# A change to a kernel

A Trainium2 kernel in raw Bass. Each change is traced through the code before it is run; then its result is given, and at the end why.

## The inputs

From the reference program:

~~~python
D_MODEL = 1024
BATCH = 1
SEQ = 2048
DEPTH = 1
CHUNK = 64
N_META = 16
Q_BLOCK = 128
MIX_WIDTH = D_MODEL
EPS = 1e-6
NEG = -1e30
DA_HEADS = 4
DA_WIDTH = MIX_WIDTH // 2
DA_V_DIM = DA_WIDTH // DA_HEADS
DA_HEAD_DIM = DA_V_DIM // 2
DA_QK = DA_HEADS * 2 * DA_HEAD_DIM
MLA_HEADS = 4
MLA_WIDTH = MIX_WIDTH - DA_WIDTH
MLA_V = MLA_WIDTH // MLA_HEADS
MLA_NOPE = 128
MLA_ROPE = 64
MLA_Q_RANK = D_MODEL // 4
MLA_KV_RANK = D_MODEL // 8
ROPE_THETA = 10000.0
IN_SIZES = (DA_QK, DA_QK, DA_WIDTH, MLA_Q_RANK, MLA_KV_RANK, MLA_ROPE)
IN_WIDTH = sum(IN_SIZES)
IN_SPLITS = tuple(int(s) for s in np.cumsum(IN_SIZES)[:-1])
D_FF = 4 * D_MODEL
kernel_name = "hymba_diffattn_mla_sandwich_block"
_drawn_inputs = setup_inputs
def setup_inputs(seed: int = 0) -> dict:
    key = jax.random.key(seed)
    ks = jax.random.split(key, 24)
    f32 = jnp.float32
    def nrm(k, shape, scale):
        return jax.random.normal(k, shape, f32) * scale
    def gain(k, shape):
        return 1.0 + 0.02 * jax.random.normal(k, shape, f32)
    return {
        "x": nrm(ks[0], (BATCH, SEQ, D_MODEL), 1.0),
        "meta_tokens": nrm(ks[1], (N_META, D_MODEL), 1.0),
        "g_attn_pre": gain(ks[2], (DEPTH, D_MODEL)),
        "w_in": nrm(ks[3], (DEPTH, D_MODEL, IN_WIDTH), D_MODEL ** -0.5),
        "da_lambda_q1": nrm(ks[4], (DEPTH, DA_HEAD_DIM), 0.1),
        "da_lambda_k1": nrm(ks[5], (DEPTH, DA_HEAD_DIM), 0.1),
        "da_lambda_q2": nrm(ks[6], (DEPTH, DA_HEAD_DIM), 0.1),
        "da_lambda_k2": nrm(ks[7], (DEPTH, DA_HEAD_DIM), 0.1),
        "g_da_sub": gain(ks[8], (DEPTH, DA_V_DIM)),
        "g_mla_q": gain(ks[9], (DEPTH, MLA_Q_RANK)),
        "w_mla_q_up": nrm(ks[10], (DEPTH, MLA_Q_RANK, MLA_HEADS * (MLA_NOPE + MLA_ROPE)), MLA_Q_RANK ** -0.5),
        "g_mla_kv": gain(ks[11], (DEPTH, MLA_KV_RANK)),
        "w_mla_kv_up": nrm(ks[12], (DEPTH, MLA_KV_RANK, MLA_HEADS * (MLA_NOPE + MLA_V)), MLA_KV_RANK ** -0.5),
        "w_o": nrm(ks[13], (DEPTH, MIX_WIDTH, D_MODEL), MIX_WIDTH ** -0.5),
        "g_attn_post": gain(ks[14], (DEPTH, D_MODEL)),
        "g_mlp_pre": gain(ks[15], (DEPTH, D_MODEL)),
        "w_ff1": nrm(ks[16], (DEPTH, D_MODEL, D_FF), D_MODEL ** -0.5),
        "w_ff2": nrm(ks[17], (DEPTH, D_FF, D_MODEL), D_FF ** -0.5),
        "g_mlp_post": gain(ks[18], (DEPTH, D_MODEL)),
    }
def setup_inputs(seed=0):
    import zlib
    import numpy as np
    out = dict(_drawn_inputs(seed))
    spreads = {}
    factors = {'g_da_sub': 26.389,
     'g_mla_q': 8.0,
     'g_mla_kv': 8.0,
     'g_attn_post': 10.396,
     'g_mlp_pre': 38.593,
     'g_mlp_post': 62.882,
     'da_lambda_k1': 4.626,
     'da_lambda_q2': 4.882}
    for name, (base, spread) in spreads.items():
        noise = np.random.default_rng([zlib.crc32(name.encode()), seed]).standard_normal(out[name].shape)
        drawn = base * np.exp(spread * noise) if base else spread * noise
        out[name] = __import__('jax').numpy.asarray(drawn.astype(out[name].dtype))
    for name, factor in factors.items():
        out[name] = (out[name] * factor).astype(out[name].dtype)
    return out
~~~

## The kernel

This version passes the check below. Parts that the changes do not touch are left out, as marked.

~~~python
import math
from contextlib import ExitStack
import numpy as np
import concourse.bass as bass
from concourse import mybir
F32 = mybir.dt.float32
F32R = mybir.dt.float32r
ALU = mybir.AluOpType
ACT = mybir.ActivationFunctionType
AX = mybir.AxisListType
P = 128
D = 1024
# ... lines 13 to 16 left out
NT = SEQ // P
KD = D // P
# ... lines 19 to 21 left out
DA_H, DA_HD, DA_V = 4, 64, 128
MLA_H, NOPE, ROPE, MLA_V = 4, 128, 64, 128
# ... lines 24 to 32 left out
LP = 2176
# ... lines 34 to 37 left out
ds = bass.ds
def f32(ap):
    return ap.bitcast(F32)
def hold(engine, sem, value):
    engine.wait_ge(sem, value)
    engine.nop(nofuse=True)
def flat(ap):
    return ap.rearrange("a p n -> p (a n)")
def aligned(nc, ctx, name, shape, dt=F32, side="left"):
    n = math.prod(shape[1:])
    tile = ctx.enter_context(nc.sbuf_tensor(name, [shape[0], n + -n % (P if n >= P else 32)], dt, side=side))[:, 0:n]
    names = ["a", "b", "c", "d"][:len(shape) - 1]
    return tile if len(names) == 1 else tile.rearrange(f"p ({' '.join(names)}) -> p {' '.join(names)}", **dict(zip(names, shape[1:])))
class Memory:
    def __init__(self, nc, ctx, used):
        self.nc, self.ctx, self.used, self.sems = nc, ctx, used, []
# ... lines 54 to 56 left out
    def sb(self, name, shape, dt=F32):
        return aligned(self.nc, self.ctx, name, shape, dt)
    def ps(self, name, cols=512):
        return self.ctx.enter_context(self.nc.psum_tensor(name, [P, cols], F32))
    def sem(self, name):
        self.sems.append(self.nc.alloc_semaphore(name))
        return self.sems[-1]
# ... lines 64 to 71 left out
        self.w_hi, self.w_lo = (mem.sb(f"w_{s}", [P, 2, KD * P], F32R) for s in ("hi", "lo"))
        self.o_hi, self.o_lo = (mem.sb(f"o_{s}", [P, L], F32R) for s in ("hi", "lo"))
# ... lines 74 to 76 left out
        for sem in self.stored:
            engine.wait_ge(sem, 32 * 2 * DA_W // P)
def in_proj(nc, io, scr, u_hi, u_lo, ident, g_col, eps, cv_w, up, shared):
    NM, NQ, FIRST, STEP = 2 * DA_W // P, len(EVEN_CHUNKS), 2, 2
# ... lines 81 to 85 left out
        mem = Memory(nc, ctx, io.used)
# ... lines 87 to 95 left out
        ps = [mem.ps(f"qk_ps{q}") for q in range(NQ - 1)] + [pt[0][:, 0:512]]
        const_loaded, eps_ready = mem.sem("ni_const_loaded"), mem.sem("ni_eps_ready")
# ... lines 98 to 103 left out
        sums_ready, hi_ready, lo_ready = (mem.sem(f"qk_{s}_ready") for s in ("sums", "hi", "lo"))
# ... lines 105 to 117 left out
                def load(n):
                    if n >= NX:
                        sp.wait_ge(xn_ready, n - NX + 1)
                    r0, rows = TILES[n]
                    sp.dma_start(xt[0:rows, n % NX, :], io.meta if n == 0 else io.x[0, r0 - META:r0 - META + rows, :]).then_inc(x_loaded[n % NX], 16)
# ... lines 123 to 194 left out
                def split(m, u):
                    act.wait_ge(w_gained, m + 1)
                    if not (isinstance(m, int) and m < FIRST):
                        act.wait_ge(sums_ready, NQ * FIRST - 1 if isinstance(m, int) and m == FIRST else NQ * (m - 1))
                    act.activation(weights(w_hi, u), w_raw[:, u], ACT.Copy).then_inc(w_hi_ready, 1)
# ... lines 200 to 254 left out
                def split(m, u):
                    dve.wait_ge(w_hi_ready, m + 1)
                    dve.tensor_tensor(weights(w_lo, u), w_raw[:, u], f32(weights(w_hi, u)), ALU.subtract).then_inc(w_lo_ready, 1)
# ... lines 258 to 302 left out
                def sums(bank, u, c0, n):
                    for k in range(KD):
                        for i, (w, a) in enumerate(((w_hi, u_hi), (w_hi, u_lo), (w_lo, u_hi))):
                            t = pe.matmul(bank[:, 0:n], weights(w, u)[:, k], a[:, k, c0:c0 + n],
                                          start=(k == 0 and i == 0), stop=(k == KD - 1 and i == 2))
                    t.then_inc(sums_ready, 1)
                def product(m, u):
                    pe.wait_ge(w_lo_ready, m + 1)
                    for q, (c0, n) in enumerate(EVEN_CHUNKS):
                        if isinstance(m, int) and m == FIRST:
                            pe.wait_ge(lo_ready, NQ * FIRST - (1 if q == 0 else 0))
                        else:
                            pe.wait_ge(lo_ready, NQ * (m - 1) + q + 1)
                        sums(ps[q], u, c0, n)
# ... lines 317 to 343 left out
        mem = Memory(nc, ctx, io.used)
# ... lines 345 to 355 left out
        ps = [mem.ps(f"cv_ps{i}") for i in range(2)]
# ... lines 357 to 360 left out
        sums_ready, ssq_ready, root_ready, rstd_ready = (mem.sem(f"cv_{s}_ready") for s in ("sums", "ssq", "root", "rstd"))
# ... lines 362 to 411 left out
                def split(g):
                    if g >= NP:
                        act.wait_ge(w_gained, 1)
                        if g < 2 * NP - 1:
                            act.wait_ge(w_read, g - NP + 1)
                        else:
                            act.wait_ge(sums_ready, N)
                    q = g % NP
                    act.activation(quarter_of(w_hi, q), cv_w[:, q * KP:(q + 1) * KP], ACT.Copy).then_inc(w_hi_ready, 1)
# ... lines 421 to 462 left out
                def split(g):
                    q = g % NP
                    dve.wait_ge(w_hi_ready, g + 1)
                    dve.tensor_tensor(quarter_of(w_lo, q), cv_w[:, q * KP:(q + 1) * KP], f32(quarter_of(w_hi, q)),
                                      ALU.subtract).then_inc(w_lo_ready, 1)
# ... lines 468 to 545 left out
    sb = lambda name, shape: aligned(nc, ctx, f"up_{name}", shape, side="right")
# ... lines 547 to 557 left out
        src = io.w_q_up[0, k * P:(k + 1) * P, :].rearrange("p (h n) -> p h n", h=MLA_H)
        to = up.q_raw[:, k]
        swapped = to[:, NQF + NR:WQ].rearrange("p (h n) -> p h n", h=MLA_H)
        for dst, part in ((to[:, 0:NQF].rearrange("p (h n) -> p h n", h=MLA_H), src[:, :, 0:NOPE]),
                          (to[:, NQF:NQF + NR].rearrange("p (h n) -> p h n", h=MLA_H), src[:, :, NOPE:NOPE + ROPE]),
                          (swapped[:, :, 0:HALF], src[:, :, NOPE + HALF:NOPE + ROPE]),
                          (swapped[:, :, HALF:ROPE], src[:, :, NOPE:NOPE + HALF])):
# ... lines 565 to 567 left out
        src = io.w_kv_up[0].rearrange("p (h n) -> p h n", h=MLA_H)
        for part in range(2):
# ... lines 570 to 572 left out
def mla_up(nc, io, scr, ident, up, ahead):
    KQ = QR // P
    NPC = SEQ // 512
    with ExitStack() as ctx:
        mem = Memory(nc, ctx, io.used)
# ... lines 578 to 591 left out
        NB = 8
        ps = [mem.ps(f"mu_ps{i}") for i in range(NB)]
# ... lines 594 to 597 left out
        sums_ready, rot_ready, fold_hi_ready = (mem.sem(f"mu_{s}_ready") for s in ("sums", "rot", "fold_hi"))
# ... lines 599 to 610 left out
        WO_AT = {jobs.index(("rope", piece, 0)): piece - 1 for piece in (1, 2)}
        takers, taken_by, outs = [], [], []
        bank, first_banks = 0, []
# ... lines 614 to 780 left out
    sb = lambda name, shape, dt: aligned(nc, ctx, f"ahead_{name}", shape, dt)
# ... lines 782 to 796 left out
    for j, src in enumerate((scr.qk_hi, scr.qk_lo)):
# ... lines 798 to 804 left out
    for j, src in enumerate((scr.qk_hi, scr.qk_lo)):
# ... lines 806 to 818 left out
        self.o_out = right(ctx, "o_out", [P, 2, 512])
# ... lines 820 to 824 left out
def attention(nc, io, scr, ident, ahead, latent):
    H = DA_H
# ... lines 827 to 829 left out
    with ExitStack() as ctx:
        mem = Memory(nc, ctx, io.used)
# ... lines 832 to 837 left out
        second, o_out = latent.second, latent.o_out
        NPT = 8
        NTB = 3
# ... lines 841 to 850 left out
        ps_t = [mem.ps(f"da_ps_t{i}") for i in range(NTB)]
# ... lines 852 to 940 left out
            return [("product" if t < tiles_of(g) else "out", b, g) + ((t,) if t < tiles_of(g) else ())
                    for b, g in groups for t in range(tiles_of(g) + 1)]
# ... lines 943 to 967 left out
        with nc.Block() as block:
# ... lines 969 to 1139 left out
            def _(pe):
# ... lines 1141 to 1167 left out
                def product(h, g, t, **at):
                    n, rows_of = kt_base[g] + t, key_cols(t)[1]
                    pe.wait_ge(copied, NKT * h + n + 1)
                    if t == 0:
                        pe.wait_ge(v_loaded[0], 32 * (h + 1))
                        if not (isinstance(h, int) and h == 0 and g == 0):
                            pe.wait_ge(o_copied, NG * h + g)
                    elif t % 4 == 1 and t > 1:
                        pe.wait_ge(v_loaded[t // 4], 16 * (h + 1))
                    c0 = P * first_tile(g, t)
                    pe.matmul(ps_o[:, c0:512], v_meta[:, :] if t == 0 else v[:, t - 1], pT[0:rows_of, n % NPT, c0:512],
                              start=t == 0, stop=t == tiles_of(g) - 1).then_inc(pv_done, 1)
                heads(pe, {"chunk": scores, "turn": turn, "product": product})
class MixStart:
    W_AHEAD, W_IN_WALK = 4, 2
    def __init__(self, nc, mem, ctx, wide, latent):
        right = lambda name, shape, dt=F32: aligned(nc, ctx, name, shape, dt, side="right")
        self.v_raw = right("ml_v_raw", [P, NT + 1, P])
        self.qs, self.o_out = latent.qs, latent.o_out
# ... lines 1187 to 1193 stand in the diff
        self.w_gained, self.w_hi_ready, self.w_lo_ready = (mem.sem(f"mo_{s}") for s in ("w_gained", "w_hi_ready", "w_lo_ready"))
        self.sq_ready, self.mean_ready, self.log_ready, self.rstd_ready, self.normed = (
            mem.sem(f"mo_y_{s}") for s in ("sq", "mean", "log", "rstd", "normed"))
# ... lines 1197 to 1203 left out
def latent_attention(nc, io, scr, ident, work, ahead, mix):
    H = MLA_H
    NG = NT // 4
    scale = MLA_SCALE
    with ExitStack() as ctx:
        mem = Memory(nc, ctx, io.used)
        keys, rope_keys = ahead.keys[:, 0::2, :], ahead.keys[:, 1::2, :]
        qs, v_raw, o_out = mix.qs, mix.v_raw, mix.o_out
# ... lines 1212 to 1217 left out
        NTB = 3
# ... lines 1219 to 1221 left out
        sq, y_rstd, ones = bias[:, 0:512], bias[:, 512:1024], bias[:, 1024:1024 + P]
# ... lines 1223 to 1230 left out
        ps_t = [mem.ps(f"ml_ps_t{i}") for i in range(NTB)]
# ... lines 1232 to 1309 left out
            return [("product" if t < tiles_of(g) else "out", b, g) + ((t,) if t < tiles_of(g) else ())
                    for b, g in groups for t in range(tiles_of(g) + 1)]
# ... lines 1312 to 1577 left out
GROUPS = (16, 16, 8, 8, 8, 8)
FF1_GROUPS = 2
KH = KD // 2
KINDS = ("p1", "p5", "p6", "p3", "p7", "p2", "p4")
# ... lines 1582 to 1593 left out
def moving_source(io, scr, g, kind):
    if kind in SUMS:
        return scr.t[g, SUMS[kind]]
    return quarter(io, scr, g, *{"p1": (0, 0), "p2": (1, 0), "p3": (1, 1)}[kind])
class Ring:
    JOBS = {2: 1, 6: 2, 10: 3, 19: 4, 23: 5}
    def __init__(self, nc, mem):
# ... lines 1601 to 1618 stand in the diff
        return self.tile[self.slot("moving", g, kind)][:, :, :]
    def load(self, sp, source, *name):
        slot = self.slot(*name)
        sp.dma_start(self.tile[slot][:, :, :], source).then_inc(self.loaded[slot], 16)
    def wait_loaded(self, engine, *name):
        engine.wait_ge(self.loaded[self.slot(*name)], 16 * self.count[name])
# ... lines 1625 to 1627 left out
    for i, place in enumerate(((0, 0), (0, 1), (1, 1))):
# ... lines 1629 to 1631 left out
    for i, (slot, kind) in enumerate(((0, "p5"), (1, "p7"))):
# ... lines 1633 to 1639 left out
    sp.dma_start(scr.t[g, SUMS["p6"]], ring.tile[2][:, :, :]).then_inc(ring.t_stored, 16)
def store_last_sum(sp, scr, ring, g):
    sp.wait_ge(ring.t_made, ring.sums_before(g) + 4)
    sp.dma_start(scr.t[g, SUMS["p4"]], ring.tile[0][:, :, :]).then_inc(ring.t_stored, 16)
# ... lines 1644 to 1659 left out
def stationary_tiles(nc, mem):
    raw = Arrays()
    raw.tile = mem.sb("st_raw", [P, 2, 2, KD, P])
    raw.loaded = [mem.sem(f"st_raw_loaded{u}") for u in range(2)]
    return raw
def load_stationary(sp, io, scr, raw, n):
    u, g = n % 2, group_of(n)
    at = n - first_of(g)
    for r in range(2):
        if g < FF1_GROUPS:
            c0 = (2 * at + r) * P
            src = io.w_ff1.rearrange("a (k p) n -> p (a k) n", p=P)[:, :, c0:c0 + P]
        else:
            m0 = KD * (g - FF1_GROUPS)
            src = scr.hid[2 * at + r, :, m0:m0 + KD, :]
# ... lines 1675 to 1686 stand in the diff
                engine.wait_ge(sem, 16 * NT // 2)
def mix_out(nc, io, scr, work, ident, ring, raw, early, mix):
    with ExitStack() as ctx:
        mem = Memory(nc, ctx, io.used)
# ... lines 1691 to 1709 stand in the diff
        x_loaded = [mem.sem(f"mo_x_loaded{u}") for u in range(2)]
        sq_ready, mean_ready, y_log_ready, y_rstd_ready, y_normed = mix.sq_ready, mix.mean_ready, mix.log_ready, mix.rstd_ready, mix.normed
        y_hi_ready, y_lo_ready, mix_ready = mix.y_hi_ready, mix.y_lo_ready, mem.sem("mo_mix_ready")
        stat_step = mem.sem("mo_stat_step")
# ... lines 1714 to 1719 stand in the diff
            with engine.Fori(2, FIRST_SUM // 2) as j:
# ... lines 1721 to 1724 left out
        FIRST_SUM = 11
        with nc.Block() as block:
            @block.sync
            def _(sp):
                def load_x(t, u):
# ... lines 1730 to 1742 stand in the diff
                for n in range(2):
                    load_stationary(sp, io, scr, raw, n)
                def body(s, u, nth, prep, post, first):
# ... lines 1746 to 1757 left out
                    if isinstance(s, int) and s == FIRST_SUM:
                        for v in range(2):
                            sp.wait_ge(u_stored[v], 16 * len(range(v, s - 2, 2)))
                        load_first_quarters(sp, io, scr, ring, 0)
# ... lines 1762 to 1774 stand in the diff
            def _(pool):
                pool.memset(ones[:, :], 1.0 / DA_V).then_inc(const_set, 1)
# ... lines 1777 to 1787 left out
            def _(act):
                act.wait_ge(const_set, 2)
                def split_w(k):
# ... lines 1791 to 1796 stand in the diff
                    act.wait_ge(stat_step, n + 1)
                    act.activation(stat[:, u, at + 1:at + 2], stat[:, u, at:at + 1], ACT.Ln, bias=eps[:, :], scale=1.0 / D).then_inc(stat_step, 1)
                    act.wait_ge(stat_step, n + 2)
                    act.activation(stat[:, u, at + 2:at + 3], stat[:, u, at + 1:at + 2], ACT.Exp, scale=-0.5).then_inc(stat_step, 1)
                def body(s, u, nth, prep, post, first):
                    if post:
                        act.wait_ge(mix_ready, s - 1)
                        rstd(ps_m[u][:, :], s, u, 0)
                    if prep:
# ... lines 1806 to 1815 stand in the diff
                    if prep:
                        act.wait_ge(mean_ready, s + 1)
                        act.activation(y_rstd[:, :], ps_r[:, :], ACT.Ln, bias=eps[:, :]).then_inc(y_log_ready, 1)
                        act.wait_ge(y_log_ready, s + 1)
                        act.activation(y_rstd[:, :], y_rstd[:, :], ACT.Exp, scale=-0.5).then_inc(y_rstd_ready, 1)
                        act.wait_ge(y_normed, s + 1)
                        act.activation(y_hi[u], y[:, u], ACT.Copy).then_inc(y_hi_ready, 1)
# ... lines 1823 to 1834 stand in the diff
                            dve.wait_ge(h_stored[u], 16 * (nth - 1))
# ... lines 1836 to 1841 left out
                        dve.tensor_tensor(h[:, u], h[:, u], xres[:, u], ALU.add).then_inc(h_ready, 1)
                    if prep:
                        dve.wait_ge(y_rstd_ready, s + 1)
                        dve.tensor_tensor(y[:, u, 0:DA_H], y[:, u, 0:DA_H], y_rstd[:, :].rearrange("p (f t) -> p f t", f=DA_H),
# ... lines 1846 to 1865 stand in the diff
                            split_w(k)
                dve.wait_ge(const_loaded, 32)
                steps(dve, body)
            @block.tensor
            def _(pe):
                pe.wait_ge(const_set, 2)
                def product(s, u, half):
                    cols = slice(512 * half, 512 * half + 512)
                    for k in range(KD):
                        if isinstance(s, int) and s == 1 and half == 0:
                            pe.wait_ge(w_lo_ready, k + 1)
                        for i, (a, w) in enumerate(((y_hi, w_hi), (y_hi, w_lo), (y_lo, w_hi))):
# ... lines 1878 to 1883 stand in the diff
                        pe.wait_ge(y_lo_ready, s)
                        if not isinstance(s, int) or s >= 3:
                            pe.wait_ge(post_ready, s - 2)
                        product(s, u, 0)
                    if prep:
                        pe.wait_ge(sq_ready, s + 1)
# ... lines 1890 to 1895 stand in the diff
                            pe.wait_ge(u_ready, s - 2)
                        for k in range(KD):
                            m = pe.transpose(ps_t[:, k * P:(k + 1) * P], hn[:, u, k * P:(k + 1) * P], ident[:, :])
                        m.then_inc(hT_ready, 1)
                steps(pe, body)
def mlp(nc, io, scr, ring, raw, early, wide):
    NFF1 = first_of(FF1_GROUPS)
    PLAIN, SUMMED = first_of(FF1_GROUPS + 1), first_of(len(GROUPS) - 1)
# ... lines 1904 to 1913 stand in the diff
        eps = mem.sb("ff_eps", [P, 1])
        sq = mem.sb("ff_sq", [P, 2, 2, 2])
        stat = mem.sb("ff_stat", [P, 2, 3, 2])
        g_post = ring.tile[0][:, 0:2, :]
# ... lines 1918 to 1929 stand in the diff
        hid_ready = mem.sem("ff_hid_ready")
        stored, added, totalled, out_added = ({s: [mem.sem(f"ff_{what}_{s}_{u}") for u in range(2)] for s in PIECES}
                                              for what in ("stored", "added", "totalled", "out_added"))
        eps_set, gain_loaded, last_loaded = (mem.sem(f"ff_{s}") for s in ("eps_set", "gain_loaded", "last_loaded"))
# ... lines 1934 to 1959 left out
        def nth(n, first=0):
# ... lines 1961 to 1982 left out
        with nc.Block() as block:
            @block.sync
            def _(sp):
# ... lines 1986 to 2021 left out
                def middle(n):
# ... lines 2023 to 2036 left out
                    if n == SUMMED + 1:
                        sp.wait_ge(mv_lo_ready, all_made)
                        sp.dma_start(g_post, io.g_mlp_post.broadcast_to([P, D]).rearrange("p (h n) -> p h n", h=2)).then_inc(gain_loaded, 16)
                        early.wait_stored(sp, early.h_stored)
                        for name in last_sum:
                            sp.wait_ge(added[name][LAST % 2], nth(LAST - GROUPS[-1], PLAIN))
# ... lines 2043 to 2049 stand in the diff
                        store("c21", n - 1)
                    if n >= 0 and n + 2 <= LAST:
# ... lines 2052 to 2099 left out
            def _(act):
                def split(kind, n):
                    if kind in ps_sum:
                        act.wait_ge(sum_made, sum_count("p3", n))
                    else:
                        act.wait_ge(raw.loaded[n % 2], 2 * nth(n))
                    if n:
# ... lines 2107 to 2113 stand in the diff
                def take(kind, n, tile, bank, taken, free=None):
                    act.wait_ge(product_done, done(kind, n))
# ... lines 2116 to 2146 left out
                    act.activation(stat[:, u, 2, r0:r1], stat[:, u, 1, r0:r1], ACT.Exp, scale=-0.5).then_inc(rstd_ready, 1)
                act.wait_ge(eps_set, 1)
# ... lines 2149 to 2162 stand in the diff
                        moving("p2", 0)
                        split("p2", 0)
# ... lines 2165 to 2199 left out
            def _(dve):
                def made_sums(n):
                    u = n % 2
                    dve.wait_ge(raw.loaded[u], 2 * nth(n))
                    if n:
                        dve.wait_ge(st_lo_ready, split_count("p7", n - 1))
                    a11, a12, a21, a22 = (raw.tile[:, u, r, KH * h:KH * h + KH] for r in range(2) for h in range(2))
                    to = {k: stationary(k, u) for k in ps_sum}
                    dve.tensor_tensor(to["p5"], a21, a22, ALU.add).then_inc(sum_made, 1)
                    dve.tensor_tensor(to["p7"], a11, a21, ALU.subtract).then_inc(sum_made, 1)
                    dve.wait_ge(sum_made, sum_count("p5", n))
                    dve.tensor_tensor(to["p6"], to["p5"], a11, ALU.subtract).then_inc(sum_made, 1)
                    dve.wait_ge(sum_made, sum_count("p6", n))
                    dve.tensor_tensor(to["p3"], a12, to["p6"], ALU.subtract).then_inc(sum_made, 1)
                def split(kind, n):
                    dve.wait_ge(st_hi_ready, split_count(kind, n))
                    dve.tensor_tensor(st_lo[kind][:, :, :], stationary(kind, n % 2), f32(st_hi[kind][:, :, :]),
                                      ALU.subtract).then_inc(st_lo_ready, 1)
                def moving(kind, g):
                    dve.wait_ge(mv_hi_ready, moving_count(kind, g))
                    dve.tensor_tensor(mv_lo[kind][:, :, :], ring.of(g, kind), f32(mv_hi[kind][:, :, :]),
                                      ALU.subtract).then_inc(mv_lo_ready, 1)
# ... lines 2222 to 2231 left out
                def add(name, n, a, b, ready):
# ... lines 2233 to 2249 left out
                def put(row):
                    for i in range(2 * row, 2 * row + 2):
                        name = LAST_ORDER[i]
                        dve.wait_ge(normed, NFIN * (LAST - SUMMED) + i + 1)
                        dve.tensor_tensor(piece[name][LAST % 2], piece[name][LAST % 2], last_h[name], ALU.add).then_inc(last_put, 1)
# ... lines 2255 to 2262 stand in the diff
                        made_sums(n + 1)
                    then("p1", n)
# ... lines 2265 to 2314 left out
            def _(pe):
                def product(kind, n, bank, start, stop):
                    pe.wait_ge(st_lo_ready, split_count(kind, n))
                    if n == first_of(group_of(n)):
                        pe.wait_ge(mv_lo_ready, moving_count(kind, group_of(n)))
                    for k in range(KH):
                        for i, (w, a) in enumerate(((st_hi, mv_hi), (st_hi, mv_lo), (st_lo, mv_hi))):
                            m = pe.matmul(bank[:, :], w[kind][:, k], a[kind][:, k], start=start and k == 0 and i == 0,
                                          stop=stop and k == KH - 1 and i == 2, skip_group_check=True)
                    m.then_inc(product_done, 1)
                def last_of_x(n):
                    pe.wait_ge(u3_taken, n + 1)
                    product("p4", n, ps_x[n % 2], False, True)
                for n in range(LAST + 1):
# ... lines 2329 to 2339 stand in the diff
                    product("p3", n, ps_w, False, True)
# ... lines 2341 to 2358 left out
def build(nc, ins, out):
    io, scr = Arrays(), Arrays()
    (io.x, io.meta, io.g_attn_pre, io.w_in, io.lam_q1, io.lam_k1, io.lam_q2, io.lam_k2, io.g_da_sub, io.g_mla_q,
     io.w_q_up, io.g_mla_kv, io.w_kv_up, io.w_o, io.g_attn_post, io.g_mlp_pre, io.w_ff1, io.w_ff2, io.g_mlp_post,
     io.ident, io.trig_tm, io.trig_fm, io.bias) = ins
    io.out, io.used = out, []
    (scr.qk_hi, scr.qk_lo, scr.c_hi, scr.c_lo, scr.v, scr.latent, scr.mq, scr.mqr, scr.w_vo, scr.yT, scr.u, scr.t, scr.hid,
     scr.acc) = (nc.dram_tensor(f"scr_{n}", s, F32).ap() for n, s in SCRATCH.items())
    with ExitStack() as ctx:
        mem = Memory(nc, ctx, io.used)
        ident = mem.sb("ident", [P, P])
        ctx.enter_context(nc.sbuf_tensor("right_edge", [P, 88], F32, side="right"))
        ahead_ctx = ctx.enter_context(ExitStack())
        with ExitStack() as up_ctx:
            up = up_weights(nc, mem, up_ctx)
            with ExitStack() as in_ctx:
                early = Memory(nc, in_ctx, io.used)
                u_hi, u_lo = (early.sb(f"u_{s}", [P, KD, LP], F32R)[:, :, U0:LP] for s in ("hi", "lo"))
# ... lines 2377 to 2382 left out
            wide = mem.sb("wide", [P, 4, LP], F32R)
            ahead = tiles_ahead(nc, mem, ahead_ctx, wide)
            mla_up(nc, io, scr, ident, up, ahead)
        with ExitStack() as mix_ctx:
# ... lines 2387 to 2391 left out
            work = aligned(nc, mix_ctx, "work", [P, DA_H, D], side="right")
            mix = MixStart(nc, mix_mem, mix_ctx, wide, latent)
# ... lines 2394 to 2399 stand in the diff
def constants():
# ... lines 2401 to 2433 left out
~~~

## The check

Each version is built for the chip and then run in the instruction-level simulator with its race detector on. The run must end, and the outputs must be finite and agree with the reference within bounds. A version can fail by a data race, a semaphore race, a deadlock, NaN or inf, wrong values, a read of memory that it has not written, or a refusal by the build. The simulator fills memory that was never written with NaN and refuses most reads of bytes that still belong to an earlier tile. The race detector takes semaphore waits and drains, with what follows from them, as order. Queue order serves between TensorE's matmuls and transposes, except in the row-tile case below; on another engine it does not order a compute instruction's write after an earlier compute instruction's read, whatever the distance. It also counts as data races, when nothing orders them, two engines on one PSUM bank and 32-partition quadrant, reads included; two matmuls from different row tiles of one tiling mode into one bank and quadrant; and two Pool instructions in which different Q7 cores both read or both write the same 16 partitions, the cores being counted from each operand's start partition. A wait on an engine's compute instruction covers its earlier compute instructions. Most reads of SBUF or PSUM bytes last written under another tensor's name are refused, padding included.

## Change 1, to the kernel above

~~~diff
--- before.py
+++ after.py
@@ -1187,7 +1187,7 @@
         self.q_hi_ready, self.q_split = latent.q_hi_ready, latent.q_split
         self.y = self.v_raw[:, 0:2 * KD].rearrange("p (u k) t -> p u k t", u=2)
         first = self.qs[:, :, :, :].rearrange("p a b n -> p (a b n)")
-        self.y_hi, self.y_lo = (first[:, D * i:D * i + D].rearrange("p (k t) -> p k t", k=KD) for i in range(2))
+        self.y_hi, self.y_lo, self.y_hi_second = (first[:, D * i:D * i + D].rearrange("p (k t) -> p k t", k=KD) for i in range(3))
         self.w_hi, self.w_lo = ([wide[:, k, D * i:D * i + D] for k in range(self.W_AHEAD)] for i in range(2))
         self.y_loaded = [mem.sem(f"mo_y_loaded{u}") for u in range(2)]
         self.w_loaded = [mem.sem(f"mo_w_loaded{v}") for v in range(4)]
@@ -1601,18 +1601,19 @@
         self.tile = [mem.sb(f"ring{i}", [P, KH, 512]) for i in range(3)]
         self.loaded = [mem.sem(f"ring_loaded{i}") for i in range(3)]
         self.t_made, self.t_stored = mem.sem("ring_t_made"), mem.sem("ring_t_stored")
-        order = [("sum", 0), ("moving", 0, 0, 3), ("moving", 0, 3, 7)]
-        order += [("sum", g) for n, g in self.JOBS.items() if n < GROUPS[0]] + [("moving", 1, 0, 7)]
+        order = [("sum", 0), ("moving", 0)]
+        order += [("sum", g) for n, g in self.JOBS.items() if n < GROUPS[0]] + [("moving", 1)]
         order += [("sum", g) for n, g in self.JOBS.items() if n > GROUPS[0]]
-        order += [("moving", g, 0, 7) for g in range(FF1_GROUPS, len(GROUPS))]
+        order += [("moving", g) for g in range(FF1_GROUPS, len(GROUPS))]
         self.count, loads = {}, [0, 0, 0]
-        for what, g, *part in order:
-            names = [("sum", g, i) for i in range(4)] if what == "sum" else [("moving", g, KINDS[i]) for i in range(*part)]
+        for what, g in order:
+            names = ([("sum", g, i) for i in range(4)] if what == "sum" else
+                     [("moving", g, kind) for kind in (KINDS if g else ("p3", "p2", "p4"))])
             for name in names:
                 slot = self.slot(*name)
                 loads[slot] += 1
                 self.count[name] = loads[slot]
-        self.sum_order = [g for what, g, *_ in order if what == "sum"]
+        self.sum_order = [g for what, g in order if what == "sum"]
     def slot(self, what, g, name):
         return (0, 1, 2, 0)[name] if what == "sum" else (len(KINDS) * g + KINDS.index(name)) % 3
     def of(self, g, kind):
@@ -1675,12 +1676,25 @@
         sp.dma_start(raw.tile[:, u, r], src).then_inc(raw.loaded[u], 16)
 class First:
     def __init__(self, nc, mem):
-        self.mv_hi, self.mv_lo = (mem.sb(f"ff_mv_{s}_p1", [P, KH, 512], F32R) for s in ("hi", "lo"))
-        self.st_hi, self.st_lo = (mem.sb(f"ff_st_{s}_p1", [P, KH, P], F32R) for s in ("hi", "lo"))
-        self.mv_hi_ready, self.mv_lo_ready, self.st_hi_ready, self.st_lo_ready = (
-            mem.sem(f"ff_{s}_ready") for s in ("mv_hi", "mv_lo", "st_hi", "st_lo"))
+        self.mv_hi, self.mv_lo, self.st_hi, self.st_lo = {}, {}, {}, {}
+        for k in KINDS[:2]:
+            self.mv_hi[k], self.mv_lo[k] = (mem.sb(f"ff_mv_{s}_{k}", [P, KH, 512], F32R) for s in ("hi", "lo"))
+            self.st_hi[k], self.st_lo[k] = (mem.sb(f"ff_st_{s}_{k}", [P, KH, P], F32R) for s in ("hi", "lo"))
+        self.mv_hi_ready, self.mv_lo_ready, self.st_hi_ready, self.st_lo_ready, self.sum_made, self.product_done = (
+            mem.sem(f"ff_{s}") for s in ("mv_hi_ready", "mv_lo_ready", "st_hi_ready", "st_lo_ready", "sum_made", "product_done"))
         self.pieces = mem.sb("ff_pieces", [P, 8 * 512])
         self.h_stored, self.u_stored = ([mem.sem(f"ff_{s}_stored{u}") for u in range(2)] for s in ("h", "u"))
+        self.ps_x = mem.ps("ff_ps_x0")
+        self.ps_r = mem.ps("ff_ps_r")
+        self.ps_m = [mem.ps(f"ff_ps_m{i}", D) for i in range(2)]
+    def more_stationary(self, nc, ctx):
+        for k in KINDS[2:4]:
+            self.st_hi[k], self.st_lo[k] = (aligned(nc, ctx, f"ff_st_{s}_{k}", [P, KH, P], F32R) for s in ("hi", "lo"))
+    def more_moving(self, wide):
+        for i, k in enumerate(KINDS[2:4]):
+            self.mv_hi[k], self.mv_lo[k] = (wide[:, 2 * i + j, 0:4 * 512].rearrange("p (k n) -> p k n", k=KH) for j in range(2))
+    def sums(self):
+        return {"p5": self.ps_r[:, :], "p6": self.ps_m[0][:, 512:D], "p7": self.ps_m[1][:, 0:512], "p3": self.ps_m[1][:, 512:D]}
     def wait_stored(self, engine, *which):
         for sems in which:
             for sem in sems:
@@ -1691,19 +1705,17 @@
         xres, hn = work[:, 0:2], work[:, 2:4]
         w_hi, w_lo = (had + [rest[:, k] for k in range(KD - len(had))] for had, rest in
                       ((had, mem.sb(f"mo_w_{s}", [P, KD - len(had), D], F32R)) for s, had in (("hi", mix.w_hi), ("lo", mix.w_lo))))
-        ones = mem.sb("mo_ones", [P, P])
-        g_post = mem.sb("mo_g_post", [P, D])
+        ones = mix.v_raw[:, 2 * KD]
+        g_post = mix.o_out[:, :, :].rearrange("p a n -> p (a n)")
         y = mix.y
-        y_hi, y_lo = ([had, mem.sb(f"mo_y_{s}", [P, KD, P], F32R)[:, :, :]] for s, had in (("hi", mix.y_hi), ("lo", mix.y_lo)))
-        sq = mem.sb("mo_sq", [P, DA_H * P])
-        y_rstd = mem.sb("mo_y_rstd", [P, DA_H * P])
+        y_hi, y_lo = [mix.y_hi, mix.y_hi_second], [mix.y_lo, mem.sb("mo_y_lo", [P, KD, P], F32R)[:, :, :]]
+        sq = y_rstd = early.pieces[:, 3 * D:3 * D + DA_H * P]
         h = early.pieces[:, 0:2 * D].rearrange("p (u n) -> p u n", u=2)
         eps = mem.sb("mo_eps", [P, 1])
         g_pre = mem.sb("mo_g_pre", [P, KD])
-        u_out = early.pieces[:, 2 * D:4 * D].rearrange("p (u k t) -> p u k t", u=2, k=KD)
+        u_out = early.pieces[:, 2 * D:3 * D].rearrange("p (k t) -> p k t", k=KD)
         stat = mem.sb("mo_stat", [P, 2, 6])
-        ps_r = mem.ps("mo_ps_r")
-        ps_m = [mem.ps(f"mo_ps_m{i}", D) for i in range(2)]
+        ps_r, ps_m = early.ps_r, early.ps_m
         ps_t = mem.ps("mo_ps_t", D)
         const_loaded, const_set = mem.sem("mo_const_loaded"), mem.sem("mo_const_set")
         w_loaded, w_hi_ready, w_lo_ready, y_loaded = mix.w_loaded, mix.w_hi_ready, mix.w_lo_ready, mix.y_loaded
@@ -1714,6 +1726,7 @@
         post_ready, h_ready, hn_ready, hT_ready = (mem.sem(f"mo_{s}_ready") for s in ("post", "h", "hn", "hT"))
         u_ready = mem.sem("mo_u_ready")
         h_stored, u_stored = early.h_stored, early.u_stored
+        sums = {k: bank.rearrange("p (k c) -> p k c", k=KH) for k, bank in early.sums().items()}
         def steps(engine, body):
             for s in range(4):
                 body(s, s % 2, s // 2, s >= 1, s >= 2, True)
@@ -1730,13 +1743,13 @@
                     sp.dma_start(xres[:, u], flat(io.x[:, ds(t * P, P), :])).then_inc(x_loaded[u], 16)
                 def store_u(t, u):
                     hold(sp, u_ready, t + 1)
-                    sp.dma_start(scr.u[:, :, ds(t * P, P)], u_out[:, u]).then_inc(u_stored[u], 16)
-                sp.dma_start(g_post[:, :], io.g_attn_post.broadcast_to([P, D])).then_inc(const_loaded, 16)
+                    sp.dma_start(scr.u[:, :, ds(t * P, P)], u_out).then_inc(u_stored[u], 16)
                 sp.dma_start(g_pre[:, :], io.g_mlp_pre).then_inc(const_loaded, 16)
                 for k in range(4 + mix.W_IN_WALK, KD):
                     load_mix_w(sp, scr, work, mix, k)
                 for sem in mix.o_stored:
                     sp.wait_ge(sem, 16 * 2 * MLA_H)
+                sp.dma_start(g_post, io.g_attn_post.broadcast_to([P, D])).then_inc(const_loaded, 16)
                 for t in range(2):
                     sp.wait_ge(w_lo_ready, t + 5)
                     load_x(t, t)
@@ -1762,13 +1775,13 @@
                     if isinstance(s, int) and s == FIRST_SUM + 2:
                         store_first_sums(sp, scr, ring, 0)
                     if isinstance(s, int) and s == FIRST_SUM + 3:
+                        sp.wait_ge(early.mv_lo_ready, 2)
                         load_last_quarter(sp, io, scr, ring, 0)
                     if isinstance(s, int) and s == FIRST_SUM + 4:
                         store_last_sum(sp, scr, ring, 0)
                     if isinstance(s, int) and s == NT:
                         sp.wait_ge(ring.t_stored, 16 * 4)
-                        for kind in KINDS[:3]:
-                            ring.load(sp, moving_source(io, scr, 0, kind), "moving", 0, kind)
+                        ring.load(sp, moving_source(io, scr, 0, "p3"), "moving", 0, "p3")
                 steps(sp, body)
                 store_u(NT - 1, (NT - 1) % 2)
             @block.gpsimd
@@ -1791,6 +1804,10 @@
                     if k >= 4:
                         act.wait_ge(w_loaded[k % 4], 16)
                     act.activation(w_hi[k], work[:, k % 4], ACT.Copy).then_inc(w_hi_ready, 1)
+                def split_moving(kind, src):
+                    act.activation(early.mv_hi[kind][:, :, :], src, ACT.Copy).then_inc(early.mv_hi_ready, 1)
+                def split_stationary(kind, src):
+                    act.activation(early.st_hi[kind][:, :, :], src, ACT.Copy).then_inc(early.st_hi_ready, 1)
                 def rstd(src, s, u, at):
                     n = 6 * (s - 2) + at
                     act.activation(hn[:, u], src, ACT.Square, accum_out=stat[:, u, at:at + 1]).then_inc(stat_step, 1)
@@ -1806,10 +1823,10 @@
                         act.wait_ge(y_loaded[u], 16 * nth + 16)
                         act.activation(sq[:, :].rearrange("p (f t) -> p f t", f=DA_H), y[:, u, 0:DA_H], ACT.Square).then_inc(sq_ready, 1)
                     if isinstance(s, int) and s == NT + 1:
-                        ring.wait_loaded(act, "moving", 0, "p1")
-                        act.activation(early.mv_hi[:, :, :], ring.of(0, "p1"), ACT.Copy).then_inc(early.mv_hi_ready, 1)
-                        act.wait_ge(raw.loaded[0], 32)
-                        act.activation(early.st_hi[:, :, :], raw.tile[:, 0, 0, 0:KH], ACT.Copy).then_inc(early.st_hi_ready, 1)
+                        act.wait_ge(ring.t_made, 3)
+                        split_moving("p6", ring.tile[2][:, :, :])
+                        act.wait_ge(early.sum_made, 2)
+                        split_stationary("p6", sums["p6"])
                     if post:
                         act.wait_ge(h_ready, s - 1)
                         rstd(h[:, u], s, u, 3)
@@ -1823,12 +1840,36 @@
                     if isinstance(s, int) and s == 0:
                         for k in range(mix.W_AHEAD, KD):
                             split_w(k)
+                    if isinstance(s, int) and s == FIRST_SUM + 1:
+                        ring.wait_loaded(act, "sum", 0, 0)
+                        split_moving("p1", ring.tile[0][:, :, :])
+                        act.wait_ge(raw.loaded[0], 32)
+                        split_stationary("p1", raw.tile[:, 0, 0, 0:KH])
+                    if isinstance(s, int) and s == FIRST_SUM + 2:
+                        act.wait_ge(ring.t_made, 1)
+                        split_moving("p5", ring.tile[0][:, :, :])
+                    if isinstance(s, int) and s == NT:
+                        act.wait_ge(early.sum_made, 1)
+                        split_stationary("p5", sums["p5"])
+                    if isinstance(s, int) and s == NT + 1:
+                        ring.wait_loaded(act, "moving", 0, "p3")
+                        split_moving("p3", ring.tile[0][:, :, :])
+                        act.wait_ge(early.sum_made, 4)
+                        split_stationary("p3", sums["p3"])
                 steps(act, body)
             @block.vector
             def _(dve):
                 def split_w(k):
                     dve.wait_ge(w_hi_ready, k + 1)
                     dve.tensor_tensor(w_lo[k], work[:, k % 4], f32(w_hi[k]), ALU.subtract).then_inc(w_lo_ready, 1)
+                def split_moving(kind, src):
+                    dve.wait_ge(early.mv_hi_ready, KINDS.index(kind) + 1)
+                    dve.tensor_tensor(early.mv_lo[kind][:, :, :], src, f32(early.mv_hi[kind][:, :, :]),
+                                      ALU.subtract).then_inc(early.mv_lo_ready, 1)
+                def split_stationary(kind, src):
+                    dve.wait_ge(early.st_hi_ready, KINDS.index(kind) + 1)
+                    dve.tensor_tensor(early.st_lo[kind][:, :, :], src, f32(early.st_hi[kind][:, :, :]),
+                                      ALU.subtract).then_inc(early.st_lo_ready, 1)
                 def body(s, u, nth, prep, post, first):
                     if post:
                         if not first:
@@ -1846,20 +1887,30 @@
                                           ALU.mult).then_inc(y_normed, 1)
                         dve.wait_ge(y_hi_ready, s + 1)
                         dve.tensor_tensor(y_lo[u], y[:, u], f32(y_hi[u]), ALU.subtract).then_inc(y_lo_ready, 1)
+                    if isinstance(s, int) and s == FIRST_SUM + 1:
+                        split_moving("p1", ring.tile[0][:, :, :])
+                        split_stationary("p1", raw.tile[:, 0, 0, 0:KH])
                     if isinstance(s, int) and s > FIRST_SUM and s <= FIRST_SUM + 4:
                         make_sum(dve, ring, 0, s - FIRST_SUM - 1)
+                    if isinstance(s, int) and s == FIRST_SUM + 2:
+                        split_moving("p5", ring.tile[0][:, :, :])
+                    a11, a12, a21, a22 = (raw.tile[:, 0, r, KH * i:KH * i + KH] for r in range(2) for i in range(2))
+                    if isinstance(s, int) and s == NT:
+                        dve.wait_ge(raw.loaded[0], 32)
+                        dve.tensor_tensor(sums["p5"], a21, a22, ALU.add).then_inc(early.sum_made, 1)
+                        dve.wait_ge(early.sum_made, 1)
+                        dve.tensor_tensor(sums["p6"], sums["p5"], a11, ALU.subtract).then_inc(early.sum_made, 1)
+                        split_stationary("p5", sums["p5"])
                     if isinstance(s, int) and s == NT + 1:
-                        dve.wait_ge(early.mv_hi_ready, 1)
-                        dve.tensor_tensor(early.mv_lo[:, :, :], ring.of(0, "p1"), f32(early.mv_hi[:, :, :]),
-                                          ALU.subtract).then_inc(early.mv_lo_ready, 1)
-                        dve.wait_ge(early.st_hi_ready, 1)
-                        dve.tensor_tensor(early.st_lo[:, :, :], raw.tile[:, 0, 0, 0:KH], f32(early.st_hi[:, :, :]),
-                                          ALU.subtract).then_inc(early.st_lo_ready, 1)
+                        split_moving("p6", ring.tile[2][:, :, :])
+                        split_stationary("p6", sums["p6"])
+                        dve.tensor_tensor(sums["p7"], a11, a21, ALU.subtract).then_inc(early.sum_made, 1)
+                        dve.tensor_tensor(sums["p3"], a12, sums["p6"], ALU.subtract).then_inc(early.sum_made, 1)
                     if post:
                         dve.wait_ge(hT_ready, s - 1)
-                        if not first:
-                            dve.wait_ge(u_stored[u], 16 * (nth - 1))
-                        dve.tensor_tensor(u_out[:, u], ps_t[:, :].rearrange("p (k t) -> p k t", k=KD),
+                        if not (isinstance(s, int) and s == 2):
+                            dve.wait_ge(u_stored[1 - u], 16 * (nth - 1 + u))
+                        dve.tensor_tensor(u_out, ps_t[:, :].rearrange("p (k t) -> p k t", k=KD),
                                           g_pre[:, :].unsqueeze(2).broadcast_to([P, KD, P]), ALU.mult).then_inc(u_ready, 1)
                     if isinstance(s, int) and s == 0:
                         for k in range(mix.W_AHEAD, KD):
@@ -1878,6 +1929,14 @@
                             m = pe.matmul(ps_m[1 - u][:, cols], a[1 - u][:, k], w[k][:, cols],
                                           start=k == 0 and i == 0, stop=k == KD - 1 and i == 2)
                     return m
+                def first_product(kind, bank):
+                    pe.wait_ge(early.mv_lo_ready, KINDS.index(kind) + 1)
+                    pe.wait_ge(early.st_lo_ready, KINDS.index(kind) + 1)
+                    for k in range(KH):
+                        for i, (w, a) in enumerate(((early.st_hi, early.mv_hi), (early.st_hi, early.mv_lo), (early.st_lo, early.mv_hi))):
+                            m = pe.matmul(bank, w[kind][:, k], a[kind][:, k], start=k == 0 and i == 0, stop=k == KH - 1 and i == 2,
+                                          skip_group_check=True)
+                    m.then_inc(early.product_done, 1)
                 def body(s, u, nth, prep, post, first):
                     has_product = not isinstance(s, int) or 1 <= s <= NT
                     if has_product:
@@ -1890,6 +1949,10 @@
                         pe.matmul(ps_r[:, :], ones[:, :], sq[:, :], start=True, stop=True).then_inc(mean_ready, 1)
                     if has_product:
                         product(s, u, 1).then_inc(mix_ready, 1)
+                    if isinstance(s, int) and s == NT + 1:
+                        first_product("p1", early.ps_x[:, :])
+                        pe.wait_ge(post_ready, NT - 1)
+                        first_product("p5", ps_m[0][:, 0:512])
                     if post:
                         pe.wait_ge(hn_ready, s - 1)
                         if not (isinstance(s, int) and s == 2):
@@ -1904,10 +1967,10 @@
     LAST = first_of(len(GROUPS)) - 1
     with ExitStack() as ctx:
         mem = Memory(nc, ctx, io.used)
-        mv_hi, mv_lo, st_hi, st_lo = ({"p1": t} for t in (early.mv_hi, early.mv_lo, early.st_hi, early.st_lo))
-        for i, k in enumerate(KINDS[1:]):
-            mv_hi[k], mv_lo[k] = (wide[:, 2 * i + j, 0:4 * 512].rearrange("p (k n) -> p k n", k=KH) if i < 2 else
-                                  mem.sb(f"ff_mv_{s}_{k}", [P, KH, 512], F32R) for j, s in enumerate(("hi", "lo")))
+        mv_hi, mv_lo, st_hi, st_lo = early.mv_hi, early.mv_lo, early.st_hi, early.st_lo
+        mem.sb("ff_st_p6_p3", [P, 4 * KH * P])
+        for k in KINDS[4:]:
+            mv_hi[k], mv_lo[k] = (mem.sb(f"ff_mv_{s}_{k}", [P, KH, 512], F32R) for s in ("hi", "lo"))
             st_hi[k], st_lo[k] = (mem.sb(f"ff_st_{s}_{k}", [P, KH, P], F32R) for s in ("hi", "lo"))
         s1, s5, u2, u3 = (mem.sb(f"ff_{s}", [P, 512]) for s in ("s1", "s5", "u2", "u3"))
         piece = {s: [early.pieces[:, 1024 * i + 512 * u:1024 * i + 512 * u + 512] for u in range(2)] for i, s in enumerate(PIECES)}
@@ -1918,12 +1981,12 @@
         junk = ring.tile[1]
         last_sum = {"c11": ring.tile[0][:, 2, :], "c21": ring.tile[0][:, 3, :]}
         last_h = {name: ring.tile[2][:, i, :] for i, name in enumerate(PIECES)}
-        ps_x = [mem.ps(f"ff_ps_x{u}") for u in range(2)]
-        ps_w, ps_z = mem.ps("ff_ps_w"), mem.ps("ff_ps_z")
-        ps_sum = {k: mem.ps(f"ff_ps_sum_{k}") for k in ("p5", "p6", "p7", "p3")}
-        st_hi_ready, st_lo_ready, sum_made = early.st_hi_ready, early.st_lo_ready, mem.sem("ff_sum_made")
+        ps_x = [early.ps_x, mem.ps("ff_ps_x1")]
+        ps_w, ps_z = early.ps_m[0][:, 0:512], mem.ps("ff_ps_z")
+        ps_sum = early.sums()
+        st_hi_ready, st_lo_ready, sum_made = early.st_hi_ready, early.st_lo_ready, early.sum_made
         mv_hi_ready, mv_lo_ready = early.mv_hi_ready, early.mv_lo_ready
-        product_done = mem.sem("ff_product_done")
+        product_done = early.product_done
         s1_taken, s5_taken, u2_taken, u3_taken, c21_taken = (mem.sem(f"ff_{s}_taken") for s in ("s1", "s5", "u2", "u3", "c21"))
         c11_made, c12_made, c22_made = (mem.sem(f"ff_{s}_made") for s in ("c11", "c12", "c22"))
         last_total, last_put, last_stored = (mem.sem(f"ff_last_{s}") for s in ("total", "put", "stored"))
@@ -2043,7 +2106,7 @@
                             sp.dma_start(last_sum[name], piece_place(scr.acc, name, LAST)).then_inc(last_loaded, 16)
                         for name in PIECES:
                             sp.dma_start(last_h[name], piece_place(io.out[0], name, LAST)).then_inc(last_loaded, 16)
-                for kind in KINDS[3:]:
+                for kind in ("p2", "p4"):
                     load_moving(0, kind)
                 for n in range(PLAIN + 1):
                     if n:
@@ -2107,7 +2170,10 @@
                         act.wait_ge(product_done, done(kind, n - 1))
                     act.activation(st_hi[kind][:, :, :], stationary(kind, n % 2), ACT.Copy).then_inc(st_hi_ready, 1)
                 def moving(kind, g):
-                    ring.wait_loaded(act, "moving", g, kind)
+                    if (kind, g) == ("p7", 0):
+                        act.wait_ge(ring.t_made, 2)
+                    else:
+                        ring.wait_loaded(act, "moving", g, kind)
                     if g:
                         act.wait_ge(product_done, done(kind, first_of(g) - 1))
                     act.activation(mv_hi[kind][:, :, :], ring.of(g, kind), ACT.Copy).then_inc(mv_hi_ready, 1)
@@ -2149,14 +2215,8 @@
                 for n in range(LAST + 1):
                     u = n % 2
                     if n == 0:
-                        moving("p5", 0)
-                        split("p5", 0)
                         take("p1", 0, s1[:, :], ps_x[0], s1_taken)
-                        moving("p6", 0)
-                        split("p6", 0)
                         take("p5", 0, s5[:, :], ps_w, s5_taken)
-                        moving("p3", 0)
-                        split("p3", 0)
                         moving("p7", 0)
                         split("p7", 0)
                         take("p6", 0, u2[:, :], ps_x[0], u2_taken)
@@ -2255,8 +2315,7 @@
                 for n in range(LAST + 1):
                     u = n % 2
                     if n == 0:
-                        made_sums(0)
-                        for kind in KINDS[1:6]:
+                        for kind in KINDS[3:6]:
                             moving(kind, 0)
                             split(kind, 0)
                     if n < LAST:
@@ -2329,11 +2388,11 @@
                     x = ps_x[n % 2]
                     if n >= 2:
                         pe.wait_ge(c21_taken, n - 1)
-                    product("p1", n, x, True, True)
                     if n:
+                        product("p1", n, x, True, True)
                         last_of_x(n - 1)
                         pe.wait_ge(c12_made, n)
-                    product("p5", n, ps_w, True, True)
+                        product("p5", n, ps_w, True, True)
                     pe.wait_ge(s1_taken, n + 1)
                     product("p6", n, x, False, True)
                     pe.wait_ge(s5_taken, n + 1)
@@ -2394,6 +2453,9 @@
             latent_attention(nc, io, scr, ident, work, ahead, mix)
             ahead_ctx.close()
             ring, raw, early = Ring(nc, mem), stationary_tiles(nc, mem), First(nc, mem)
+            early.more_moving(wide)
+            with ExitStack() as place:
+                early.more_stationary(nc, place)
             mix_out(nc, io, scr, work, ident, ring, raw, early, mix)
         mlp(nc, io, scr, ring, raw, early, wide)
     clear_used(nc, io.used)
~~~

### Trace

1. The hunks in order.
 - MixStart: a third [P, 8, 128] view of `qs`, `y_hi_second`.
 - Ring: group 0 now counts moving loads only for p3, p2 and p4.
 - First: p1/p5 split tiles; p6/p3 stationary tiles from a temporary stack; p6/p3 moving tiles in `wide`; `sum_made` and `product_done`; PSUM `ps_x` (1 bank), `ps_r` (1), `ps_m` (4); `sums()` maps p5 to `ps_r`, p6 to `ps_m[0]` upper half, p7/p3 to `ps_m[1]`.
 - mix_out: `ones`, `g_post`, `sq`, `y_rstd`, `u_out` moved; `ps_t` stays.
 - sync: one `u_out`, later `g_post` load, a wait `mv_lo_ready >= 2`, only p3 reloaded.
 - ACT, DVE, PE: splits, sums and two products moved into steps 12 to 17.
 - mlp: reuses these tiles, banks and semaphores and drops the moved group-0 work.
 - build: allocates p6/p3 stationary tiles and closes their stack before mix_out.

2. PSUM space. First holds 1 + 1 + 4 = 6 banks. mix_out adds `ps_t` with 2, making 8. mlp adds `ff_ps_x1` and `ff_ps_z`, again 8. It fits.

3. Temporary p6/p3 stationary tiles. Each is 4 * 128 * 4 = 2048 bytes, 8192 in all. After `place` closes, the first allocation in mix_out is `mo_w_hi`, with 4 rows of 4096 bytes, so the tiles lie on `w_hi[4]` and `w_hi[5]`. Does ACT overwrite them while the last product reads? That product runs at s = 16 and raises `mix_ready` to 16. ACT at s = 17 runs `act.wait_ge(mix_ready, s - 1)`, that is 16, before the p6 and p3 splits. DVE's low parts wait on `st_hi_ready`, which follows. In mlp `ff_st_p6_p3` is the first allocation, 2048 elements, and keeps those bytes from others. Reads and writes go by the `ff_st_*` names.

4. p6/p3 moving tiles sit in `wide`, where `mix.w_hi`/`mix.w_lo` have rows 0 to 3. They are written from s = 17 on, after the same `mix_ready` wait, and under the same tensor name.

5. Moved small buffers. `v_raw` has NT + 1 = 17 rows; `y` takes rows 0 to 15, so `ones` at row 16 is free of `y`. `g_post` in `o_out` holds 2 * 512 = 1024 values, and its load follows the `mix.o_stored` waits. `sq` and `y_rstd` share bytes: PE reads `sq`, `mean_ready` follows, then the Ln writes. ACT's next Square at s + 1 comes after ACT's wait `y_normed >= s + 1` in the previous step, so DVE's read of `y_rstd` is done.

6. Single `u_out`. At s = 3: u = 1, nth = 1, wait `u_stored[0] >= 16`, the store of t = 0. At s = 4: u = 0, nth = 2, wait `u_stored[1] >= 16`, the store of t = 1. At s = 17: u = 1, nth = 8, wait `u_stored[0] >= 128`, eight stores on that parity. The counts match.

7. Does the later `g_post` load deadlock DVE's `const_loaded` 32? Before it sync loads weights k = 6 and 7 into slots last used by k = 2 and 3, within W_AHEAD. `o_stored` belongs to the earlier walk. DVE's remaining `split_w` calls come after; the sync waits on `w_lo_ready, t + 5` come after the load. The body of `load_mix_w` is left out; nothing printed forms a cycle.

8. Writing p5 to `ps_r` at s = 16. The last mean matmul and Ln read of `ps_r` are at s = 15. DVE at s = 15 waits `y_rstd_ready >= 16`, which follows ACT's Ln. No prep is left at s = 16. Ordered.

9. Writing p6 to `ps_m[0][:, 512:D]` at s = 16. Product s = 15 wrote `ps_m[0]`, and post at s = 16 reads it. DVE's own wait `sum_made >= 1` covers its earlier post read. ACT's Square of it precedes the statistics that DVE's post uses (that wait stands in omitted lines). PE at s = 16 writes `ps_m[1]`, other banks.

10. Who reads p5's bank next? DVE at s = 16:
 `dve.tensor_tensor(sums["p5"], a21, a22, ALU.add).then_inc(early.sum_made, 1)`
 `dve.wait_ge(early.sum_made, 1)`
 `dve.tensor_tensor(sums["p6"], sums["p5"], a11, ALU.subtract).then_inc(early.sum_made, 1)`.
 The last one reads `ps_r`. ACT at s = 16 runs `act.wait_ge(early.sum_made, 1)` and then `split_stationary("p5", sums["p5"])`, an activation that also reads `ps_r`. Both are released by the same increment, 0 to 1. Is there an order from elsewhere? DVE waits for ACT only later, in `split_stationary("p5")` with `st_hi_ready >= 2`, after the p6 subtract was issued. ACT does not wait for value 2 until s = 17. So ACT's read and DVE's read of one bank, all four quadrants, are unordered.

11. Do two reads count? The Trainium skill's PSUM page states that ScalarE and VectorE on one bank and quadrant collide, reads against reads included. The check counts this too. In mlp `split` waits `sum_count("p3", n)`, that is until all four sums are made, so the same hazard is closed there; here the value 1 leaves it open.

12. The other sums. For p6 ACT waits 2. DVE's later p3 subtract reads p6's bank after `split_stationary("p6")`, whose wait `st_hi_ready >= 3` follows ACT's read. For p3 ACT waits 4, and p7 shares neither p3's nor p6's bank. p7 and p3 overwrite `ps_m[1]` at s = 17 after DVE's post of that step. Only p5 is exposed.

13. A second place: DVE's `split_moving("p1", ring.tile[0])` precedes `make_sum(0)`, which appears to write slot 0. The only printed wait between them is on ACT's `st_hi_ready`. `make_sum` is left out, so this stays undecided.

14. PE's `first_product("p5", ps_m[0][:, 0:512])` waits `post_ready >= 15`, so DVE's s = 16 post read is past, and ACT's Square is before it. `first_product("p1")` uses `ps_x`, unused before.

15. Weighing. Space, counts and reused bytes hold where visible, and no earlier hang was found. The unordered ACT and DVE reads of `ps_r` at s = 16 exist in every run, because no wait separates them. The forecast is a data race reported as a PSUM bank conflict on `ps_r`.

Verdict before the run: it fails with a data race (chance of passing: 4 in 100).

### Result

The version failed with a data race.

~~~text
PsumBankConflict: PSUM bank conflict (core 0): Activation READ(ff_ps_r) and the earlier DVE READ(ff_ps_r) both use PSUM bank 1, partitions 0-31, and nothing orders them: the earlier instruction is DVE instruction #2164 and engine Activation is only synchronized with DVE instructions through #2163.
Prior Instruction I-15437 : DVE TensorTensor wait:S[ff_sum_made]>=1 out=[dt.float32@ff_ps_m0_set+512:[[1024, 128], [1, 512]]] in=[dt.float32@ff_ps_r_set:[[512, 128], [1, 512]], dt.float32@st_raw_set:[[4096, 128], [1, 512]]] op=AluOpType.subtract  update:S[ff_sum_made]++1
Current Instruction I-15205 : ACT Activation wait:S[ff_sum_made]>=1 out=[dt.float32r@ff_st_hi_p5_set:[[512, 128], [1, 512]]] in=[dt.float32@ff_ps_r_set:[[512, 128], [1, 512]], 0, 1, 0] func=ActivationFunctionType.Copy  update:S[ff_st_hi_ready]++1
~~~

## Why change 1 failed

Another version passed the same check. Against the failing version:

~~~diff
--- before.py
+++ after.py
@@ -1825,7 +1825,6 @@
                     if isinstance(s, int) and s == NT + 1:
                         act.wait_ge(ring.t_made, 3)
                         split_moving("p6", ring.tile[2][:, :, :])
-                        act.wait_ge(early.sum_made, 2)
                         split_stationary("p6", sums["p6"])
                     if post:
                         act.wait_ge(h_ready, s - 1)
@@ -1849,7 +1848,7 @@
                         act.wait_ge(ring.t_made, 1)
                         split_moving("p5", ring.tile[0][:, :, :])
                     if isinstance(s, int) and s == NT:
-                        act.wait_ge(early.sum_made, 1)
+                        act.wait_ge(early.sum_made, 2)
                         split_stationary("p5", sums["p5"])
                     if isinstance(s, int) and s == NT + 1:
                         ring.wait_loaded(act, "moving", 0, "p3")
~~~

At s = NT, DVE adds into `sums["p5"]`, which is `ps_r`, and raises `sum_made` to 1. Two instructions then wait on that same value. DVE's `dve.tensor_tensor(sums["p6"], sums["p5"], a11, ALU.subtract)` (I-15437) and ACT's `split_stationary("p5", sums["p5"])` after `act.wait_ge(early.sum_made, 1)` (I-15205) both read `ps_r`, bank 1. Value 1 covers the add, likely DVE #2163. The subtract is #2164 and nothing covers it. DVE's wait on `st_hi_ready` comes after the subtract, so it does not help.

The passing kernel has the same subtract reading p5. There, `split` protects it with `act.wait_ge(sum_made, sum_count("p3", n))`, later than the subtract.

In the repair, ACT waits for 2 before the p5 split, a value the subtract itself raises, so its read is finished. This cures the fault. The removed wait for 2 before the p6 split is then redundant: ACT has already waited for 2 one step earlier.

The rule is stated by the check and reported by the message. The Trainium skill's PSUM page agrees: ScalarE and VectorE on one bank and quadrant collide, reads included, and colliding readers mostly get wrong data. On trn2 the two readers would therefore mostly get wrong data if the reads overlapped (not run).

The trace in hindsight. Step 10 decided it: "Both are released by the same increment, 0 to 1." Step 11 supplied the rule for two reads. The recounted numbers hold: 8 banks, 8192 bytes, `mix_ready` 16, `u_stored` 128, `st_hi_ready` 2 and 3. Steps 7, 8, 9, 11 and 14 lean partly on left-out lines: `load_mix_w`, the rest of `steps`, the statistics waits, `sum_count` and the `post_ready` increments. Step 13's doubt about `make_sum` overwriting slot 0 stayed open. The passing version keeps those lines unchanged, as far as the printed repair shows, and ran clean in the simulator.

To carry over. When sums in PSUM are made on VectorE and split on ScalarE, check that ScalarE's wait also covers VectorE's later reads of that bank, or that VectorE waits for ScalarE's read before them, since two reads of one bank and quadrant collide.
